# A change to a kernel

A Trainium2 kernel in raw Bass. Each change is traced through the code before it is run; then its result is given, and at the end why.

## The inputs

From the reference program:

~~~python
D_MODEL = 1024
BATCH = 1
SEQ = 2048
DEPTH = 1
DEC_BATCH = 8
DEC_SEQ = 8
PAST_LEN = 16384
PAGE_SIZE = 128
MIX_W = D_MODEL
N_HEADS_ATT = 8
N_KV_HEADS = 2
HEAD_DIM_ATT = 64
GQA_GROUP = N_HEADS_ATT // N_KV_HEADS
ATT_W = N_HEADS_ATT * HEAD_DIM_ATT
WINDOW = 128
ATT_BLOCK = WINDOW
NUM_BUCKETS = 32
MAX_DISTANCE = 128
N_HEADS_MLSTM = 4
DV_MLSTM = (MIX_W - ATT_W) // N_HEADS_MLSTM
DK_MLSTM = DV_MLSTM // 2
MLSTM_W = N_HEADS_MLSTM * DV_MLSTM
MLSTM_CHUNK = 64
D_FF = 4 * D_MODEL
EPS = 1e-6
SPLIT_SIZES = (ATT_W, N_KV_HEADS * HEAD_DIM_ATT, N_KV_HEADS * HEAD_DIM_ATT,
               N_HEADS_MLSTM * DK_MLSTM, N_HEADS_MLSTM * DK_MLSTM, MLSTM_W, MLSTM_W,
               2 * N_HEADS_MLSTM)
IN_COLS = sum(SPLIT_SIZES)
kernel_name = 'hymba_swa_sink_mlstm_decode_step'
_drawn_inputs = setup_inputs
def setup_inputs(seed: int = 0) -> dict:
    key = jax.random.key(seed)
    ks = jax.random.split(key, 24)
    f32 = jnp.float32
    nrm = lambda k, shape, scale: scale * jax.random.normal(k, shape, f32)
    win_cache = min(WINDOW, PAST_LEN)
    return {
        'x_prompt': nrm(ks[0], (BATCH, SEQ, D_MODEL), 1.0),
        'x_sample': nrm(ks[1], (DEC_BATCH, DEC_SEQ, D_MODEL), 1.0),
        'cache_k_win': nrm(ks[2], (DEPTH, DEC_BATCH, win_cache, N_KV_HEADS, HEAD_DIM_ATT), 1.0),
        'cache_v_win': nrm(ks[3], (DEPTH, DEC_BATCH, win_cache, N_KV_HEADS, HEAD_DIM_ATT), 1.0),
        'state_C': nrm(ks[4], (DEPTH, DEC_BATCH, N_HEADS_MLSTM, DK_MLSTM, DV_MLSTM), 0.3),
        'state_n': nrm(ks[5], (DEPTH, DEC_BATCH, N_HEADS_MLSTM, DK_MLSTM), 0.3),
        'state_m': 1.0 + nrm(ks[6], (DEPTH, DEC_BATCH, N_HEADS_MLSTM), 0.5),
        'rel_bias': nrm(ks[7], (NUM_BUCKETS, N_HEADS_ATT), 0.5),
        'norm_mix': 1.0 + nrm(ks[8], (DEPTH, D_MODEL), 0.02),
        'w_in': nrm(ks[9], (DEPTH, D_MODEL, IN_COLS), D_MODEL ** -0.5),
        'b_gates': jnp.concatenate([nrm(ks[10], (DEPTH, N_HEADS_MLSTM), 0.1),
                                    3.0 + nrm(ks[11], (DEPTH, N_HEADS_MLSTM), 0.1)], axis=-1),
        'attn_sinks': nrm(ks[12], (DEPTH, N_HEADS_ATT), 0.5),
        'norm_attn_out': 1.0 + nrm(ks[13], (DEPTH, ATT_W), 0.02),
        'norm_mlstm_out': 1.0 + nrm(ks[14], (DEPTH, MLSTM_W), 0.02),
        'w_out': nrm(ks[15], (DEPTH, MIX_W, D_MODEL), MIX_W ** -0.5),
        'norm_mlp': 1.0 + nrm(ks[16], (DEPTH, D_MODEL), 0.02),
        'w_up': nrm(ks[17], (DEPTH, D_MODEL, D_FF), D_MODEL ** -0.5),
        'w_down': nrm(ks[18], (DEPTH, D_FF, D_MODEL), D_FF ** -0.5),
        'norm_final': 1.0 + nrm(ks[19], (D_MODEL,), 0.02),
    }
def setup_inputs(seed=0):
    import zlib
    import numpy as np
    out = dict(_drawn_inputs(seed))
    spreads = {}
    factors = {'attn_sinks': 8.0,
     'norm_attn_out': 5.334,
     'norm_mlstm_out': 5.588,
     'norm_mlp': 3.784,
     'norm_final': 2.839}
    for name, (base, spread) in spreads.items():
        noise = np.random.default_rng([zlib.crc32(name.encode()), seed]).standard_normal(out[name].shape)
        drawn = base * np.exp(spread * noise) if base else spread * noise
        out[name] = __import__('jax').numpy.asarray(drawn.astype(out[name].dtype))
    for name, factor in factors.items():
        out[name] = (out[name] * factor).astype(out[name].dtype)
    return out
~~~

## The kernel

This version passes the check below. Parts that the changes do not touch are left out, as marked.

~~~python
import math
from contextlib import ExitStack
import concourse.bass as bass
from concourse import mybir
F32 = mybir.dt.float32
F32R = mybir.dt.float32r
ALU = mybir.AluOpType
ACT = mybir.ActivationFunctionType
AX_X = mybir.AxisListType.X
P = 128
D = 1024
KT = D // P
SEQ = 2048
DECB, DECT = 8, 8
NS = DECB * DECT
H, KVH, DH = 8, 2, 64
GQ = H // KVH
WIN = 128
HM, DK, DV = 4, 64, 128
FF = 4 * D
NBUCKET = 32
EPS = 1e-6
LEAST = -3e38
MASKED = -1e30
C_QA, C_KA, C_VA, C_QM, C_KM, C_VM = 0, 512, 640, 768, 1024, 1280
C_END = 2312
NQ = 4
TQ = SEQ // NQ
BLK = TQ // P
TMAX = TQ + NS
FM_TILES = [(0, 1), (2, 3), (4,), (5, 6), (7,), (8,)]
FM_COLS = [C_QA, C_QA + 256, C_KA, C_QM, C_KM, C_KM + P]
N_FM = 9
TMW = 290
N_TM, N_OP, OPW = 4, 4, 256
FC = 512
NC = FF // FC
U_F, U_T, U_O, U_M = 0, 6, 10, 14
UNITS = U_M + 4 * NC
PIECES = 2 * UNITS
RAW = 2
UNIT_BUFS = 2
WMAX = KT * TMW
def unit_of(u):
    if u < U_T:
        return "F", u, P * len(FM_TILES[u])
    if u < U_O:
        return "T", u - U_T, TMW
    if u < U_M:
        return "O", u - U_O, OPW
    return "M", u - U_M, 256
def dmas_of(u):
    return 2 if u == U_T else 1
LANDED, _n = [], [0] * RAW
for _p in range(PIECES):
    _n[_p % RAW] += dmas_of(_p // 2)
    LANDED.append(_n[_p % RAW])
LANDED_PER = list(_n)
S_IN = 16 * (1 + 16 + 3 + 4 + 32)
PER_VEC, PER_ACT = 124, 12
class Signal:
    def __init__(self, sem, per, first=0):
        self.sem, self.per, self.first = sem, per, first
        self.n = 0
    newest = None
    def by(self, ins, k=1):
        ins.then_inc(self.sem, k)
        self.n += k
        Signal.newest = (self, self.n)
        return self.n
    @staticmethod
    def settle(eng, q):
        sig, n = Signal.newest
        sig.wait(eng, q, n)
    def wait(self, eng, q, n):
        v = q * self.per + n + self.first
        if isinstance(v, int) and v <= 0:
            return
        eng.wait_ge(self.sem, v)
def tokens_of(last):
    if last:
        return TMAX, [(j, P) for j in range(BLK)] + [(BLK, NS)], [(0, TMAX // 2), (TMAX // 2, TMAX // 2)]
    return TQ, [(j, P) for j in range(BLK)], [(0, TQ)]
MLP_HEAD = [("U", 0)]
MLP_BODY = 3
MLP_TAIL = [("U", NC - 1), ("D", NC - 2), ("D", NC - 1)]
def hymba_layer(nc, x_prompt, x_sample, cache_k_win, cache_v_win, state_C, state_n, state_m, rel_bias,
# ... lines 88 to 92 left out
    with ctx:
        def sb(name, shape, dt=F32, where=ctx):
            return where.enter_context(nc.sbuf_tensor(name, shape, dt))
        raw = [sb(f"w_raw{s}", [P, WMAX // 2]) for s in range(RAW)]
        w_hi = [sb(f"w_hi{b}", [P, WMAX], F32R) for b in range(UNIT_BUFS)]
        w_lo = [sb(f"w_lo{b}", [P, WMAX], F32R) for b in range(UNIT_BUFS)]
# ... lines 99 to 115 left out
        PT = sb("PT", [P, 4, 4 * P])
        st = sb("st", [P, 160])
# ... lines 118 to 133 left out
        DT = sb("DT", [P, HM, P], where=phase)
        ST = sb("ST", [P, HM, P], where=phase)
# ... lines 136 to 150 left out
        def flat(t):
            return t[(slice(None),) * len(t.shape)].rearrange("p a b c -> p (a b c)" if len(t.shape) == 4 else "p a b -> p (a b)")
# ... lines 153 to 156 left out
        s_bias = flat(bias)[:, 0:768].rearrange("p (n k) -> p n k", n=4)
        ckT = flat(bias)[:, 1024:2048].rearrange("p (b c) -> p b c", b=DECB)
        qIm = flat(bias0).rearrange("p (b i t) -> p b i t", b=DECB, i=2)
        Cs = vm[:, 0:BLK, :, :].rearrange("p j h e -> p (j h) e")
        omf = flat(om)
        cv = omf[:, 0:1024].rearrange("p (b c) -> p b c", b=DECB)
        qs = omf[:, 1024:1280].rearrange("p (b h t) -> p b h t", b=DECB, h=GQ)
        osn = omf[:, 1280:1536]
        osg = omf[:, 1536:1792].rearrange("p (h t) -> p h t", h=GQ)
        smask = omf[0:NS, 1792:1984].rearrange("p (n t) -> p n t", n=3)
        ofseq = omf[0:NS, 1984:1992]
        zs = slice(TQ, TMAX)
        ps = [ctx.enter_context(nc.psum_tensor(f"ps{b}", [P, 512], F32)) for b in range(8)]
        bias_dram = nc.dram_tensor("bias_rows", [H, P, 3 * P], F32, kind="Internal").ap()
        def signal(name, per, first=0):
            return Signal(ctx.enter_context(nc.semaphore(name)), per, first)
        const_in = signal("const_in", 0)
        setup = signal("setup", 0)
        bias_row = signal("bias_row", 0)
        bias_sb = signal("bias_sb", 0)
        bias_out = signal("bias_out", 0)
        bias_in = signal("bias_in", 0)
        w_landed = [signal(f"w_landed{s}", 16 * LANDED_PER[s]) for s in range(RAW)]
        w_high = signal("w_high", PIECES)
        w_split = signal("w_split", PIECES, RAW)
        x_in = [signal(f"x_in{j}", 16 * (j < BLK)) for j in range(BLK + 1)]
        ssq = signal("ssq", 3 * BLK)
        var = signal("var", 3 + 2 * BLK)
        guess = signal("guess", 3 + 2 * BLK)
        normed = signal("normed", 2 * BLK)
        turned = signal("turned", 4 * BLK)
        gained = signal("gained", 6 * BLK)
        high = signal("high", 6 * BLK)
        split = signal("split", 6 * BLK)
        fm_out, fm_read = signal("fm_out", N_FM), signal("fm_read", N_FM)
        swapped = signal("swapped", 32)
        tm_out, tm_read = signal("tm_out", 4 * BLK), signal("tm_read", 4 * BLK)
        op_out, op_read = signal("op_out", 4 * BLK), signal("op_read", 4 * BLK)
        up_out, up_read = signal("up_out", 4 * NC), signal("up_read", 4 * NC)
        u_sq = signal("u_sq", 4 * NC)
        u_high, u_split = signal("u_high", 4 * NC), signal("u_split", 4 * NC)
        dn_out, dn_read = signal("dn_out", 2 * BLK * NC), signal("dn_read", 2 * BLK * NC)
        y_made = signal("y_made", BLK)
        y_out = [signal(f"y_out{j}", 16 * 2) for j in range(2)]
        fin_out = signal("fin_out", 0)
        f_abs, l_one, lf_ok = signal("f_abs", 1), signal("l_one", 1), signal("lf_ok", 1)
        g_rows, r_rows, g_cols, c_cols = signal("g_rows", 1), signal("r_rows", 1), signal("g_cols", 1), signal("c_cols", 3)
        sc_out, sc_read = signal("sc_out", 2 * BLK), signal("sc_read", H * BLK)
        negmax, sumexp, es_arg, es_ok = signal("negmax", BLK), signal("sumexp", H * BLK), signal("es_arg", BLK), signal("es_ok", BLK)
        p_ok = signal("p_ok", H * BLK)
        pt_out, pt_vec, pt_act = signal("pt_out", 4 * BLK), signal("pt_vec", 2 * BLK), signal("pt_act", 2 * BLK)
        o_out, o_sq, o_sum, o_ss = signal("o_out", BLK), signal("o_sq", BLK), signal("o_sum", BLK), signal("o_ss", BLK)
        m_out, m_add, ib_ok, d_ok = signal("m_out", BLK), signal("m_add", BLK), signal("ib_ok", BLK), signal("d_ok", BLK)
        s_out, s_ok = signal("s_out", BLK), signal("s_ok", BLK)
        k_out, kw_ok = signal("k_out", BLK), signal("kw_ok", BLK)
        qi_ok, n_out, n_read = signal("qi_ok", BLK), signal("n_out", BLK), signal("n_read", BLK)
        c_out, c_ok = signal("c_out", BLK), signal("c_ok", BLK)
        e_o = signal("e_o", BLK)
        h_ok, h_sq, hn_ok, h_out = signal("h_ok", BLK), signal("h_sq", BLK), signal("hn_ok", BLK), signal("h_out", BLK)
        carried = signal("carried", 2)
        (s_in, s_bias0, s_abs, s_lone, s_lf, s_rows, s_rowsok, s_rrows, s_cols, s_ccols, s_kout, s_kok, s_qin, s_sout, s_nmax, s_sum,
         s_esa, s_esok, s_mout, s_ib, s_dadd, s_d, s_tout, s_k2, s_st, s_q, s_kw, s_eo, s_h, s_hsq, s_hn, s_hout,
         s_p_ok, s_ptout, s_ptv, s_pta, s_o, s_os, s_on, s_osq, s_osum, s_oss, s_kwm, s_c, s_cok, s_new, s_res, s_nst) = (
            signal("s_" + n, 0) for n in (
                "in bias0 abs lone lf rows rowsok rrows cols ccols kout kok qin sout nmax sum "
                "esa esok mout ib dadd d tout k2 st q kw eo h hsq hn hout "
                "p_ok ptout ptv pta o os on osq osum oss kwm c cok new res nst").split())
        bias_ps, setup0, bias0_ok, vec_end = signal("bias_ps", 0), signal("setup0", 0), signal("bias0_ok", 1), signal("vec_end", 0)
        kwin_ps, kwin_ok = signal("kwin_ps", 0), signal("kwin_ok", 0)
        vec = signal("vec", PER_VEC)
        act = signal("act", PER_ACT)
        bucket = bias[0:NBUCKET + 1, 0:2, :].rearrange("p a b -> p (a b)")[:, 0:3 * P]
        bias_by_distance = bias[0:H, 2:4, :].rearrange("p a b -> p (a b)")[:, 0:3 * P]
        rel_rows = bias[0:NBUCKET + 1, 4, 0:H]
        def unit_shape(u):
            kind, i, w = unit_of(u)
            return (4, 512) if kind == "M" and mlp_unit(i)[0] == "D" else (KT, w)
        def mlp_unit(m):
            order = MLP_HEAD + [(k, c) for i in range(MLP_BODY) for k, c in (("U", 2 * i + 1), ("D", 2 * i), ("U", 2 * i + 2), ("D", 2 * i + 1))] + MLP_TAIL
            kind, c = order[m // 2]
            return kind, c, m % 2
        every = [v for v in locals().values() if isinstance(v, Signal)]
        chunk_parity = {}
        kinds = MLP_HEAD + [(k, c) for i in range(MLP_BODY) for k, c in (("U", 2 * i + 1), ("D", 2 * i), ("U", 2 * i + 2), ("D", 2 * i + 1))] + MLP_TAIL
        for n, (kind, c) in enumerate(kinds):
            chunk_parity[U_M + 2 * n] = chunk_parity[U_M + 2 * n + 1] = c % 2
        block = ctx.enter_context(nc.Block())
        @block.sync
        def _(sp):
            for dst, src in ((square[:, :, :], c_square),                              (bias[0:NBUCKET, 4, 0:H], rel_bias), (bucket, c_bucket),
                             (g_final[:, :], norm_final.partition_broadcast(P)),
                             (sink[:, :], attn_sinks[0, :].partition_broadcast(P)),
                             (bgate[:, :], b_gates[0, :].partition_broadcast(P))):
                sp.dma_start(dst, src).then_inc(const_in.sem, 16)
            with nc.allow_non_contiguous_dma("a few gains, one element a row"):
                for dst, g in ((gains[:, 0, :], norm_mix), (gains[:, 2, :], norm_mlp), (gains[:, 1, 0:4], norm_attn_out), (gains[:, 1, 4:8], norm_mlstm_out)):
                    sp.dma_start(dst, g[0, :].rearrange("(k p) -> p k", p=P)).then_inc(const_in.sem, 16)
            def load(q, p, src, shift=0):
                s = p % RAW
                w_split.wait(sp, q, p + 1 - RAW + shift)
                n = src.shape[1] * src.shape[2]
                dst = raw[s][:, 0:n].rearrange("p (a b) -> p a b", b=src.shape[2])
                sp.dma_start(dst, src).then_inc(w_landed[s].sem, 16)
            def mlp_piece(q, p, kind, c, half, k, shift=0):
                if kind == "U":
                    src = w_up[0, k * 512:(k + 1) * 512, bass.ds(c * FC + half * 256, 256)].rearrange("(a p) n -> p a n", p=P)
                else:
                    src = w_down[0, bass.ds(c * FC + k * 256, 256), half * 512:(half + 1) * 512].rearrange("(a p) n -> p a n", p=P)
                load(q, p, src, shift)
            def quarter(q):
                for u in range(U_M):
                    kind, i, w = unit_of(u)
                    for k in range(2):
                        p = 2 * u + k
                        r = slice(k * 512, (k + 1) * 512)
                        if kind == "F":
                            src = w_in[0, r, FM_COLS[i]:FM_COLS[i] + w]
                        elif kind == "O":
                            src = w_out[0, r, i * OPW:(i + 1) * OPW]
                        elif i:
                            c = C_VM + i * TMW - P
                            src = w_in[0, r, c:c + TMW]
                        else:
                            s = p % RAW
                            w_split.wait(sp, q, p + 1 - RAW)
                            dst = raw[s][:, 0:4 * TMW].rearrange("p (a b) -> p a b", b=TMW)
                            for a, b, c in ((0, P, C_VA), (P, TMW, C_VM)):
                                sp.dma_start(dst[:, :, a:b], w_in[0, r, c:c + b - a].rearrange("(a p) n -> p a n", p=P)).then_inc(w_landed[s].sem, 16)
                            continue
                        load(q, p, src.rearrange("(a p) n -> p a n", p=P))
                p = 2 * U_M
                for m in range(2):
                    for k in range(2):
                        mlp_piece(q, p, "U", 0, m, k)
                        p += 1
                with sp.Fori(0, MLP_BODY) as i:
                    at = p
                    for kind, c in (("U", 2 * i + 1), ("D", 2 * i), ("U", 2 * i + 2), ("D", 2 * i + 1)):
                        for half in range(2):
                            for k in range(2):
                                mlp_piece(q, at, kind, c, half, k, 16 * i)
                                at += 1
                p += 16 * MLP_BODY
                for kind, c in MLP_TAIL:
                    for half in range(2):
                        for k in range(2):
                            mlp_piece(q, p, kind, c, half, k)
                            p += 1
# ... lines 305 to 307 left out
        def unit_used(eng, q, last, u, i):
            T, tiles, splits = tokens_of(last)
            NT, NN = len(tiles), len(splits)
# ... lines 311 to 317 left out
            else:
                kind, c, half = mlp_unit(n)
                if kind == "U":
                    up_out.wait(eng, q, 4 * NN * c + 2 * NN * (half + 1) + 8 * NN * i)
                else:
                    dn_out.wait(eng, q, 2 * NT * c + NT * (half + 1) + 4 * NT * i)
        def split_act(eng, q, last, u, k, i=0):
            p = 2 * u + k
            n = split_len(u)
            w_landed[p % RAW].wait(eng, q, 16 * LANDED[p] + 16 * 16 // RAW * i)
            if k == 0:
                before = u - UNIT_BUFS
                if u == 0 and not (isinstance(q, int) and q == 0):
                    unit_used(eng, q - 1, last, UNITS - 2, 0)
                elif u == 1:
                    dn_out.wait(eng, q, 0)
                elif before == U_M + 1 and not isinstance(i, int):
                    unit_used(eng, q, last, before, 0)
                    dn_out.wait(eng, q, 4 * len(tokens_of(last)[1]) * i)
                elif u > 1:
                    unit_used(eng, q, last, before, i)
            b = u % UNIT_BUFS
            w_high.by(eng.activation(w_hi[b][:, k * n:(k + 1) * n], raw[p % RAW][:, 0:n], ACT.Copy))
        def split_vec(eng, q, u, k, i=0):
            p = 2 * u + k
            n = split_len(u)
            b = u % UNIT_BUFS
            w_high.wait(eng, q, p + 1 + 16 * i)
            w_split.by(eng.tensor_tensor(w_lo[b][:, k * n:(k + 1) * n], raw[p % RAW][:, 0:n],
                                         w_hi[b][:, k * n:(k + 1) * n].bitcast(F32), ALU.subtract))
        def split_len(u):
            a, b = unit_shape(u)
            return a * b // 2
        def mlp_walk(eng, q, last, step):
            u = U_M
            for kind, c in MLP_HEAD:
                for half in range(2):
                    step(kind, c, half, u, 0)
                    u += 1
            with eng.Fori(0, MLP_BODY) as i:
                v = u
                for kind, c in (("U", 2 * i + 1), ("D", 2 * i), ("U", 2 * i + 2), ("D", 2 * i + 1)):
                    for half in range(2):
                        step(kind, c, half, v, i)
                        v += 1
            u += 8 * MLP_BODY
            for kind, c in MLP_TAIL:
                for half in range(2):
                    step(kind, c, half, u, 0)
                    u += 1
        def count_check(*names):
            for sig in names:
                assert sig.n == sig.per, (sig.sem.name, sig.n, sig.per)
            for sig in names:
                sig.n = 0
        def y_tile(j):
            return wide[:, 4 * (j % 2):4 * (j % 2) + 4, :].rearrange("p a b -> p (a b)")
        def xn_tile(j):
            return y_tile(j)
        def score_at(h):
            return 2 * (h % 2) + h // GQ, (h // 2) % 2 * 2 * P
        def turned_at(b):
            return b // 2 + 2 * (b % 2)
        def tmp_tile(n):
            return PT[:, n % 2, :]
        @block.gpsimd
        def _(pool):
            pool.wait_ge(bias_sb.sem, 1)
            pool.dma_start(bias_dram, bias_by_distance.unsqueeze(1).broadcast_to([H, P, 3 * P])).then_inc(bias_out.sem, 16)
            setup0.by(pool.memset(bias0[:, :, :], MASKED))
            pool.wait_ge(bias_out.sem, 16)
            for h in range(H):
# ... lines 390 to 399 left out
            QL = NQ - 1
            c_ok.wait(pool, QL, BLK)
            h_ok.wait(pool, QL, BLK)
            pt_out.wait(pool, QL, 4 * BLK)
            s_bias0.by(pool.memset(s_bias, MASKED))
            pool.dma_start(ck, cache_k_win[0].rearrange("b w g d -> w b (g d)")).then_inc(s_in.sem, 16)
            pool.dma_start(cv, cache_v_win[0].rearrange("b w g d -> w b (g d)")).then_inc(s_in.sem, 16)
            pool.dma_start(omf[0:NS, 1792:1992], c_sample).then_inc(s_in.sem, 16)
            with nc.allow_non_contiguous_dma("n, and short rows of the bias"):
# ... lines 409 to 430 left out
                for par in range(2):
                    rs = slice(par * DK, (par + 1) * DK)
                    pool.dma_start(C_sample[0].rearrange("b h d e -> (b h) d e").rearrange("(n g) d e -> g d n e", g=2)[par], Cs[rs, :, 0:DV]).then_inc(s_res.sem, 16)
                    pool.dma_start(n_sample[0].rearrange("b h d -> (b h) d").rearrange("(n g) d -> g d n", g=2)[par], Cs[rs, :, DV]).then_inc(s_res.sem, 16)
            vec_end.wait(pool, 0, 1)
            with nc.allow_non_contiguous_dma("a few state values"):
                for par in range(2):
# ... lines 438 to 444 left out
            pool.wait_ge(s_res.sem, 16 * 4)
            y_out[0].wait(pool, NQ - 1, 16 * 3)
            y_out[1].wait(pool, NQ - 1, 16 * 2)
        @block.scalar
        def _(eng):
            def exp(out, in_, **kw):
                return eng.activation(out, in_, ACT.Exp, **kw)
            def guess_rsqrt(q, n, v, y):
                var.wait(eng, q, n)
                t = act.by(eng.activation(y, v, ACT.Ln))
                act.wait(eng, q, t)
                guess.by(exp(y, y, scale=-0.5))
            def high_part(q, n, dst, src):
                gained.wait(eng, q, n)
                high.by(eng.activation(dst, src, ACT.Copy))
            def norm(q, tiles, base, which):
                NT = len(tiles)
                for j, R in tiles:
                    if which == 0:
                        x_in[j].wait(eng, q, 16)
                    elif which == 1:
                        op_read.wait(eng, q, 4 * NT)
                    else:
                        dn_read.wait(eng, q, 2 * NC * NT)
                    ssq.wait(eng, q, NT * which + j)
                    ssq.by(eng.activation(PT[0:R, 2:4, :].rearrange("p a b -> p (a b)"), x1[0:R, j, :], ACT.Square, accum_out=st[0:R, j:j + 1]))
                guess_rsqrt(q, which + 1 + (2 * NT if which else 0), st[:, 8:8 + BLK + 1], st[:, 16:16 + BLK + 1])
                if which == 2:
                    return
                for m in range(2 * NT):
                    j, R = tiles[m // 2]
                    k = 4 * (m % 2)
                    high_part(q, base + m + 1, a_hi[:, k:k + 4, j * P:j * P + R], tmp_tile(m)[:, 0:4 * R].rearrange("p (k t) -> p k t", k=4))
            def quarter(q, last):
                T, tiles, splits = tokens_of(last)
                NT, NN = len(tiles), len(splits)
                for sig in every:
                    sig.n = 0
                for j, R in tiles:
                    src = x_sample.rearrange("b t d -> (b t) d") if j == BLK else x_prompt[0, bass.ds(q * TQ + j * P, P), :]
                    y_made.wait(eng, q, 0)
                    eng.dma_start(x1[0:R, j, :], src).then_inc(x_in[j].sem, 16)
                up_out.wait(eng, q, 0)
                norm(q, tiles, 0, 0)
                dn_out.wait(eng, q, 0)
                o = 0
                for u in range(U_T):
# ... lines 492 to 517 left out
                for j in range(BLK):
# ... lines 519 to 541 left out
                    for b in (2, 3):
                        pt_out.wait(eng, q, 4 * j + b + 1)
                        pt_act.by(eng.activation(PT[:, b, :], ps[turned_at(b)][:, :], ACT.Copy))
                    o_out.wait(eng, q, j + 1)
                    o_sq.by(eng.activation(osq[:, :], ps[7][:, :], ACT.Square))
# ... lines 547 to 552 left out
                if not last:
                    bias0_ok.by(eng.activation(bias0[:, :, :], bias[:, :, 0:P], ACT.Copy))
                    carried.by(eng.activation(kk[:, :, 0:P], kk[:, :, TQ:TQ + P], ACT.Copy))
                    carried.by(eng.activation(vv[:, 0, :], vv[:, BLK, :], ACT.Copy))
                for u in range(U_O, U_M):
                    split_act(eng, q, last, u + 1, 0)
                    split_act(eng, q, last, u + 1, 1)
                norm(q, tiles, 4 * NT, 1)
                def step(kind, c, half, u, i):
# ... lines 562 to 565 left out
                    if kind == "U":
                        b = chunk_parity[u]
                        if not (isinstance(c, int) and c < 2):
                            dn_out.wait(eng, q, 2 * NT * (c - 1))
                        for t in range(2):
                            for s, (off, w) in enumerate(splits):
                                l = (half * 2 + t) * NN + s
                                o = 4 * NN * c + l
                                up_out.wait(eng, q, o + 1)
                                if not (isinstance(c, int) and c == 0 and l < 2):
                                    u_sq.wait(eng, q, o - 1)
                                    u_high.wait(eng, q, o - 1)
                                up_read.by(eng.activation(relu[:, l % 2, 0:w], ps[l % 4][:, 0:w], ACT.Relu))
                                up_read.wait(eng, q, o + 1)
                                u_high.by(eng.activation(u_hi[b][:, half * 2 + t, off:off + w], relu[:, l % 2, 0:w], ACT.Square))
                    if not end:
# ... lines 582 to 584 left out
                for j, R in tiles:
                    dst = y_sample.rearrange("b t d -> (b t) d") if j == BLK else y_prompt[0, bass.ds(q * TQ + j * P, P), :]
                    y_made.wait(eng, q, j + 1)
                    eng.dma_start(dst, y_tile(j)[0:R, :]).then_inc(y_out[j % 2].sem, 16)
            def sample_act():
                q, NT, cs, j = NQ - 1, BLK + 1, zs, BLK
# ... lines 591 to 615 left out
                for h in range(HM):
                    ins = exp(DT[0:NS, h, 0:NS], DT[0:NS, h, 0:NS], bias=cols[0:NS, 1, 0, h:h + 1])
                s_d.by(ins)
                s_nmax.wait(eng, 0, 1)
                for n in range(4):
                    s_sum.by(exp(s_p[:, n, :], s_p[:, n, :], bias=st[:, 64 + n:65 + n], accum_out=st[:, 72 + n:73 + n]))
                s_esa.wait(eng, 0, 1)
                s_esok.by(exp(st[:, 80:84], st[:, 80:84]))
                s_eo.by(exp(og[0:NS, :, :].rearrange("p h e -> p (h e)"), om[0:NS, BLK, :], scale=-1.0))
                s_ptout.wait(eng, 0, 2)
                pv = ps[1][:, :].rearrange("p (n k) -> p n k", n=2)
                eng.activation(s_pt[:, 2:4, 0:P], pv[:, :, 0:P], ACT.Copy)
                s_pta.by(eng.activation(s_pt[0:NS, 2:4, P:2 * P], pv[0:NS, :, P:2 * P], ACT.Copy))
                s_h.wait(eng, 0, 1)
                s_hsq.by(eng.activation(og[0:NS, :, :], hm[0:NS, :, :], ACT.Square))
                s_os.wait(eng, 0, 1)
                for h in range(H):
                    g, par = h // GQ, h % 2
                    eng.dma_start(osn[par * DH:(par + 1) * DH, (h // 2) * NS:(h // 2 + 1) * NS], osg[g * DH:(g + 1) * DH, h % GQ, :]).then_inc(s_on.sem, 16)
                s_on.wait(eng, 0, 16 * H)
                s_osq.by(eng.activation(osq[:, 0:4 * NS], osn[:, :], ACT.Square))
                high_part(q, 2 * NT + 2 * j + 1, a_hi[:, 0:4, cs], ogain[:, 0:4 * NS].rearrange("p (k t) -> p k t", k=4))
                guess_rsqrt(q, 1 + 2 * j + 1, st[0:NS, 96:97], st[0:NS, 97:98])
                guess_rsqrt(q, 1 + 2 * j + 2, st[0:NS, 104:108], st[0:NS, 108:112])
                high_part(q, 2 * NT + 2 * j + 2, a_hi[:, 4:8, cs], ogain[:, 0:4 * NS].rearrange("p (k t) -> p k t", k=4))
                s_res.wait(eng, 0, 16 * 4)
            split_act(eng, 0, False, 0, 0)
            split_act(eng, 0, False, 0, 1)
            with eng.Fori(0, NQ - 1) as q:
                quarter(q, False)
            count_check(act)
            quarter(NQ - 1, True)
        @block.vector
        def _(eng):
            def then(ins, q):
                vec.wait(eng, q, vec.by(ins))
            def tt(out, a, b, op):
                return eng.tensor_tensor(out, a, b, op)
            def refine(q, n, v, y, out, tmp):
                guess.wait(eng, q, n)
                then(tt(tmp, y, y, ALU.mult), q)
                then(tt(tmp, tmp, v, ALU.mult), q)
                then(eng.tensor_scalar(tmp, tmp, -0.5, 1.5, ALU.mult, ALU.add), q)
                then(tt(out, y, tmp, ALU.mult), q)
            def low_part(q, n, dst, src, hi):
                high.wait(eng, q, n)
                split.by(tt(dst, src, hi.bitcast(F32), ALU.subtract))
            def norm(q, tiles, base, which):
                NT = len(tiles)
                ssq.wait(eng, q, NT * (which + 1))
                var.by(eng.tensor_scalar(st[:, 8:8 + BLK + 1], st[:, 0:BLK + 1], 1.0 / D, EPS, ALU.mult, ALU.add))
                n = which + 1 + (2 * NT if which else 0)
                var.wait(eng, q, n)
                refine(q, n, st[:, 8:8 + BLK + 1], st[:, 16:16 + BLK + 1], st[:, 132:132 + BLK + 1], st[:, 140:140 + BLK + 1])
                if which == 2:
                    for j, R in tiles:
                        y_out[j % 2].wait(eng, q, 16 * (j // 2))
                        y_made.by(eng.scalar_tensor_tensor(y_tile(j)[0:R, :], x1[0:R, j, :], st[0:R, 132 + j:133 + j], g_final[0:R, :], ALU.mult, ALU.mult))
                    return
                def rows_normed(j, R):
                    if j >= 2:
                        turned.wait(eng, q, (2 * NT if which else 0) + 2 * (j - 1))
                    normed.by(eng.tensor_scalar(xn_tile(j)[0:R, :], x1[0:R, j, :], st[0:R, 132 + j:133 + j], None, ALU.mult))
                def low(m):
                    j, R = tiles[m // 2]
                    k = 4 * (m % 2)
                    s = slice(j * P, j * P + R)
                    low_part(q, base + m + 1, a_lo[:, k:k + 4, s], tmp_tile(m)[:, 0:4 * R].rearrange("p (k t) -> p k t", k=4), a_hi[:, k:k + 4, s])
                if which == 0:
                    y_out[0].wait(eng, q, 0)
                    y_out[1].wait(eng, q, 0)
                rows_normed(*tiles[0])
                rows_normed(*tiles[1])
                for m in range(2 * NT):
                    j, R = tiles[m // 2]
                    k = 4 * (m % 2)
                    turned.wait(eng, q, (2 * NT if which else 0) + m + 1)
                    b = 4 + m % 4
                    gain = gains[:, 2 if which else 0, k:k + 4].unsqueeze(2).broadcast_to([P, 4, R])
                    if m >= 2:
                        split.wait(eng, q, base + m - 1)
                    gained.by(tt(tmp_tile(m)[:, 0:4 * R].rearrange("p (k t) -> p k t", k=4), ps[b][:, 0:4 * R].rearrange("p (k t) -> p k t", k=4), gain, ALU.mult))
                    if m:
                        low(m - 1)
                    if m % 2 and m // 2 + 2 < NT:
                        rows_normed(*tiles[m // 2 + 2])
                low(2 * NT - 1)
            def tm_parts(i):
                a, b = i * TMW, (i + 1) * TMW
                ends = [(0, P, lambda j, s: vv[:, j + 1, s])]
                for h in range(HM):
                    ends.append((P * (h + 1), P * (h + 2), lambda j, s, h=h: vm[:, j, h, s]))
                ends += [(640, 1152, lambda j, s: om[:, j, s]), (1152, 1160, lambda j, s: gz[:, j, s])]
                for lo, hi, dst in ends:
                    if max(a, lo) < min(b, hi):
                        yield max(a, lo) - a, min(b, hi) - a, slice(max(a, lo) - lo, min(b, hi) - lo), dst
# ... lines 712 to 729 left out
            def stabilise(q, n, w, before, buffers, rel, out, ready):
                Mrow, grow, brow, _ = buffers
                then(tt(Mrow, Mrow, before, ALU.max), q)
                then(tt(rel, before, Mrow, ALU.subtract), q)
                then(eng.scalar_tensor_tensor(out(0), Mrow, -1.0, brow, ALU.mult, ALU.subtract), q)
                then(tt(out(32), grow, before, ALU.subtract), q)
                ready.by(tt(out(64), grow, Mrow[:, :, w - 1:w].broadcast_to([HM, n, w]), ALU.subtract))
            def prompt_gates(q):
                buffers = (Mrow, grow, brow, Mswap)
                gates(q, P, slice(0, BLK), BLK, P, buffers, f_abs, l_one, lf_ok, g_rows)
                then(eng.tensor_copy(mp[:, 0:1], mp[:, BLK:BLK + 1]), q)
                for j in range(BLK):
                    then(eng.scalar_tensor_tensor(mp[:, j + 1:j + 2], Mrow[:, j, P - 1:P], mp[:, j:j + 1], brow[:, j, P - 1:P], ALU.max, ALU.add), q)
                stabilise(q, BLK, P, mp[:, 0:BLK].unsqueeze(2).broadcast_to([HM, BLK, P]), buffers, Mrel[:, :, :], lambda r: rows[r:r + HM, :, :], r_rows)
# ... lines 744 to 837 left out
            def mix_block(q, NT, j):
                cs = slice(j * P, (j + 1) * P)
                if j:
                    pt_out.wait(eng, q, 4 * j)
                for h in range(H):
                    if h % GQ == 0:
# ... lines 844 to 876 left out
                n_out.wait(eng, q, j + 1)
                c_out.wait(eng, q, j + 1)
                for i in range(2):
                    ins = eng.scalar_tensor_tensor(Cst[:, i, :], Cst[:, i, :], ib[:, i, P - 1:P], ps[6][:, i * (DV + 1):(i + 1) * (DV + 1)], ALU.mult, ALU.add)
                c_ok.by(ins)
                num = [ps[4 + b][:, 0:2 * (DV + 1)].rearrange("p (h e) -> p h e", h=2) for b in range(2)]
                for b in range(2):
# ... lines 884 to 894 left out
                for b in range(2):
                    pt_out.wait(eng, q, 4 * j + b + 1)
                    if j and b == 0:
                        o_out.wait(eng, q, j)
                    pt_vec.by(eng.tensor_copy(PT[:, b, :], ps[turned_at(b)][:, :]))
                h_sq.wait(eng, q, j + 1)
                then(eng.tensor_reduce(st[:, 100:104], og[:, :, :], AX_X, ALU.add), q)
# ... lines 902 to 922 left out
            def quarter(q, last):
                T, tiles, splits = tokens_of(last)
                NT, NN = len(tiles), len(splits)
                for sig in every:
                    sig.n = 0
                norm(q, tiles, 0, 0)
                for u in range(U_T):
                    split_vec(eng, q, u + 1, 0)
                    split_vec(eng, q, u + 1, 1)
                dn_out.wait(eng, q, 0)
                then(eng.memset(vm[:, :, :, DV], 1.0), q)
                o = 0
# ... lines 935 to 945 left out
                prompt_gates(q)
                bias0_ok.wait(eng, q, 0)
                for j in range(BLK):
                    mix_block(q, NT, j)
# ... lines 950 to 965 left out
                def step(kind, c, half, u, i):
# ... lines 967 to 970 left out
                    if kind == "U":
                        b = chunk_parity[u]
                        def low(l, o, t, off, w):
                            u_high.wait(eng, q, o + 1)
                            u_split.by(tt(u_lo[b][:, half * 2 + t, off:off + w], usq[:, l % 2, 0:w], u_hi[b][:, half * 2 + t, off:off + w].bitcast(F32), ALU.subtract))
                        for t in range(2):
                            for s, (off, w) in enumerate(splits):
                                l = (half * 2 + t) * NN + s
                                o = 4 * NN * c + l
                                up_read.wait(eng, q, o + 1)
                                if not (isinstance(c, int) and c == 0 and l < 2):
                                    u_split.wait(eng, q, o - 1)
                                u_sq.by(tt(usq[:, l % 2, 0:w], relu[:, l % 2, 0:w], relu[:, l % 2, 0:w], ALU.mult))
                                u_sq.wait(eng, q, o + 1)
                                low(l, o, t, off, w)
                            if t == 0 and not end:
                                split_vec(eng, nq, nu, 1, i)
                    else:
                        dn_read.wait(eng, q, 2 * NT * c)
                        for n, (j, R) in enumerate(tiles):
                            o = 2 * NT * c + half * NT + n
                            dn_out.wait(eng, q, o + 1)
                            xs = x1[0:R, j, half * 512:half * 512 + 512]
                            dn_read.by(tt(xs, xs, ps[4 + n % 4][0:R, :], ALU.add))
                            if n == 1 and not end:
                                split_vec(eng, nq, nu, 1, i)
                mlp_walk(eng, q, last, step)
                norm(q, tiles, 0, 2)
            for t, v in ((mp, 0.0), (Cst, 0.0), (kk, 0.0), (vv, 0.0), (rows, 0.0), (st, 1.0), (gz, 0.0)):
                setup.by(eng.memset(t[(slice(None),) * len(t.shape)], v))
            const_in.wait(eng, 0, 16 * 10)
            setup.by(eng.tensor_scalar(nsink[:, :], sink[:, :], -1.0, None, ALU.mult))
            setup.by(eng.memset(bias[NBUCKET:NBUCKET + 1, 4, 0:H], MASKED))
            bias_ps.wait(eng, 0, 1)
            bias_sb.by(eng.tensor_copy(bias_by_distance, ps[0][0:H, 0:3 * P]))
            setup.wait(eng, 0, 9)
            bias_in.wait(eng, 0, 16 * H)
            setup0.wait(eng, 0, 1)
            eng.sem_inc(w_split.sem, RAW)
            split_vec(eng, 0, 0, 0)
            split_vec(eng, 0, 0, 1)
            with eng.Fori(0, NQ - 1) as q:
                quarter(q, False)
            count_check(vec)
            quarter(NQ - 1, True)
            vec_end.by(eng.tensor_copy(st[:, 150:151], st[:, 151:152]))
        @block.tensor
        def _(eng):
            def gemm(out, lhs, rhs, ks):
                last = ks[-1]
                for k in ks:
                    (lh, ll), (rh, rl) = lhs(k), rhs(k)
                    eng.matmul(out, lh, rh, start=(k == ks[0]), stop=False)
                    eng.matmul(out, lh, rl, start=False, stop=False)
                    ins = eng.matmul(out, ll, rh, start=False, stop=(k == last))
                return ins
            def w_at(u, k, a, n):
                b, w = u % UNIT_BUFS, unit_shape(u)[1]
                s = slice(k * w + a, k * w + a + n)
                return w_hi[b][:, s], w_lo[b][:, s]
            def a_at(k, off, n):
                return a_hi[:, k, off:off + n], a_lo[:, k, off:off + n]
            def unit_ready(q, u, i=0):
                w_split.wait(eng, q, 2 * (u + 1) + 16 * i)
            def turn(q, tiles, which):
                NT = len(tiles)
# ... lines 1037 to 1048 left out
            def mix_block(q, NT, j):
                cs = slice(j * P, (j + 1) * P)
                pt_vec.wait(eng, q, 2 * j)
                pt_act.wait(eng, q, 2 * j)
                if j:
                    var.wait(eng, q, 1 + 2 * j)
# ... lines 1055 to 1072 left out
                if j:
                    c_ok.wait(eng, q, j)
                else:
                    c_cols.wait(eng, q, 3)
# ... lines 1077 to 1080 left out
                s_ok.wait(eng, q, j + 1)
                c_ok.wait(eng, q, j)
                for h in range(HM):
                    i, par = h // 2, h % 2
# ... lines 1085 to 1090 left out
                for h in range(HM):
                    i, par = h // 2, h % 2
                    ins = eng.matmul(ps[6][par * DK:(par + 1) * DK, i * (DV + 1):(i + 1) * (DV + 1)], kw[:, h, :], vm[:, j, h, :], start=True, stop=True)
                c_out.by(ins)
                for b in range(4):
                    g, half = b // 2, b % 2
                    p_ok.wait(eng, q, H * j + GQ * (g + 1))
                    for hh in range(GQ):
                        ins = eng.transpose(ps[turned_at(b)][:, hh * P:(hh + 1) * P], wide[:, GQ * g + hh, half * P:(half + 1) * P], ident[:, :])
                    pt_out.by(ins)
                pt_vec.wait(eng, q, 2 * j + 2)
                pt_act.wait(eng, q, 2 * j + 2)
                for g in range(KVH):
                    for par in range(2):
# ... lines 1105 to 1114 left out
            def sample_pe():
                q, NT = NQ - 1, BLK + 1
                s_in.wait(eng, 0, S_IN)
                s_lf.wait(eng, 0, 1)
                c_ok.wait(eng, q, BLK)
                pt_vec.wait(eng, q, 2 * BLK)
                var.wait(eng, q, 1 + 2 * BLK)
                gained.wait(eng, q, 2 * NT + 2 * BLK)
# ... lines 1123 to 1203 left out
            def quarter(q, last):
                T, tiles, splits = tokens_of(last)
                NT, NN = len(tiles), len(splits)
                for sig in every:
                    sig.n = 0
                dn_read.wait(eng, q, 0)
                turn(q, tiles, 0)
                up_read.wait(eng, q, 0)
                o = 0
                for u in range(U_T):
# ... lines 1214 to 1243 left out
                swapped.wait(eng, q, 32)
                carried.wait(eng, q, 0)
                for j in range(BLK):
                    mix_block(q, NT, j)
                if last:
                    sample_pe()
                    var.wait(eng, q, 2 * NT)
                    kwin_ps.by(eng.transpose(ps[6][:, 0:P], kk[:, 0, TQ:TQ + P], ident[:, :]))
                pt_vec.wait(eng, q, 2 * BLK)
                var.wait(eng, q, 1 + 2 * NT)
                split.wait(eng, q, 4 * NT)
# ... lines 1255 to 1265 left out
                    kwin_ok.wait(eng, 0, 1)
                turn(q, tiles, 1)
                op_read.wait(eng, q, 4 * NT)
                def step(kind, c, half, u, i):
                    unit_ready(q, u, i)
                    b = chunk_parity[u]
                    if kind == "U":
                        for t in range(2):
                            for s, (off, w) in enumerate(splits):
                                l = (half * 2 + t) * NN + s
                                o = 4 * NN * c + l
                                if not (isinstance(c, int) and c == 0 and l < 4):
                                    up_read.wait(eng, q, o - 3)
                                ins = gemm(ps[l % 4][:, 0:w], lambda k: w_at(u, k, t * P, P), lambda k: a_at(k, off, w), range(KT))
                                up_out.by(ins)
                    else:
                        u_split.wait(eng, q, 4 * NN * (c + 1))
                        for n, (j, R) in enumerate(tiles):
                            o = 2 * NT * c + half * NT + n
                            if n < 4 and half == 0:
                                dn_read.wait(eng, q, 2 * NT * c)
                            else:
                                dn_read.wait(eng, q, o - (4 if n >= 4 else NT + n - (n + 4 if n + 4 < NT else n)) + 1)
                            ins = gemm(ps[4 + n % 4][0:R, :], lambda k: (u_hi[b][:, k, j * P:j * P + R], u_lo[b][:, k, j * P:j * P + R]), lambda k: w_at(u, k, 0, 512), range(4))
                            dn_out.by(ins)
                mlp_walk(eng, q, last, step)
            const_in.wait(eng, 0, 16 * 10)
            setup.wait(eng, 0, 9)
            bias_ps.by(eng.matmul(ps[0][0:H, 0:3 * P], rel_rows, bucket, start=True, stop=True))
            bias_sb.wait(eng, 0, 1)
            with eng.Fori(0, NQ - 1) as q:
                quarter(q, False)
            quarter(NQ - 1, True)
_INS = ['x_prompt', 'x_sample', 'cache_k_win', 'cache_v_win', 'state_C', 'state_n', 'state_m', 'rel_bias',
        'norm_mix', 'w_in', 'b_gates', 'attn_sinks', 'norm_attn_out', 'norm_mlstm_out', 'w_out', 'norm_mlp',
        'w_up', 'w_down', 'norm_final']
_OUTS = [(1, SEQ, D), (DECB, DECT, D), (1, 1, WIN, KVH, DH), (1, 1, WIN, KVH, DH), (1, 1, HM, DK, DV),
         (1, 1, HM, DK), (1, 1, HM), (1, DECB, WIN, KVH, DH), (1, DECB, WIN, KVH, DH),
         (1, DECB, HM, DK, DV), (1, DECB, HM, DK), (1, DECB, HM)]
def constants():
    import numpy as np
    i = np.arange(P)
    square = np.zeros((P, 5, P), np.float32)
    square[:, 0] = i[:, None] == i[None, :]
    square[:, 1] = i[:, None] <= i[None, :]
    square[:, 2] = -square[:, 1]
    square[:, 3] = np.where(i[:, None] <= i[None, :], 0.0, MASKED)
    square[:, 4] = 1.0
    bucket = np.zeros((NBUCKET + 1, 3 * P), np.float32)
    exact = NBUCKET // 2
    for n in range(3 * P):
        d = 2 * P - 1 - n
        if not 0 <= d <= WIN:
# ... lines 1319 to 1333 left out
def kernel(**inputs):
# ... lines 1335 to 1340 left out
    for name, a in [(n, inputs[n]) for n in _INS] + list(constants().items()):
        a = _np.ascontiguousarray(a)
        arrays[f"in_{name}_dram"] = a
        args.append(nc.dram_tensor(f"in_{name}_dram", a.shape, _mybir.dt.from_np(a.dtype), kind="ExternalInput").ap())
    for i, shape in enumerate(_OUTS):
        args.append(nc.dram_tensor(f"out_{i}_dram", shape, F32, kind="ExternalOutput").ap())
# ... lines 1347 to 1350 left out
~~~

## The check

Each version is built for the chip and then run in the instruction-level simulator with its race detector on. The run must end, and the outputs must be finite and agree with the reference within bounds. A version can fail by a data race, a semaphore race, a deadlock, NaN or inf, wrong values, a read of memory that it has not written, or a refusal by the build. The simulator fills memory that was never written with NaN and refuses most reads of bytes that still belong to an earlier tile.

## Change 1, to the kernel above

~~~diff
--- before.py
+++ after.py
@@ -180,7 +180,7 @@
         w_high = signal("w_high", PIECES)
         w_split = signal("w_split", PIECES, RAW)
         x_in = [signal(f"x_in{j}", 16 * (j < BLK)) for j in range(BLK + 1)]
-        ssq = signal("ssq", 3 * BLK)
+        ssq = signal("ssq", 3 * BLK, 1)
         var = signal("var", 3 + 2 * BLK)
         guess = signal("guess", 3 + 2 * BLK)
         normed = signal("normed", 2 * BLK)
@@ -192,28 +192,28 @@
         swapped = signal("swapped", 32)
         tm_out, tm_read = signal("tm_out", 4 * BLK), signal("tm_read", 4 * BLK)
         op_out, op_read = signal("op_out", 4 * BLK), signal("op_read", 4 * BLK)
-        up_out, up_read = signal("up_out", 4 * NC), signal("up_read", 4 * NC)
+        up_out, up_read = signal("up_out", 4 * NC, 1), signal("up_read", 4 * NC, 1)
         u_sq = signal("u_sq", 4 * NC)
         u_high, u_split = signal("u_high", 4 * NC), signal("u_split", 4 * NC)
-        dn_out, dn_read = signal("dn_out", 2 * BLK * NC), signal("dn_read", 2 * BLK * NC)
-        y_made = signal("y_made", BLK)
-        y_out = [signal(f"y_out{j}", 16 * 2) for j in range(2)]
+        dn_out, dn_read = signal("dn_out", 2 * BLK * NC, 1), signal("dn_read", 2 * BLK * NC, 1)
+        y_made = signal("y_made", BLK, 1)
+        y_out = [signal(f"y_out{j}", 16 * 2, 1) for j in range(2)]
         fin_out = signal("fin_out", 0)
         f_abs, l_one, lf_ok = signal("f_abs", 1), signal("l_one", 1), signal("lf_ok", 1)
         g_rows, r_rows, g_cols, c_cols = signal("g_rows", 1), signal("r_rows", 1), signal("g_cols", 1), signal("c_cols", 3)
         sc_out, sc_read = signal("sc_out", 2 * BLK), signal("sc_read", H * BLK)
         negmax, sumexp, es_arg, es_ok = signal("negmax", BLK), signal("sumexp", H * BLK), signal("es_arg", BLK), signal("es_ok", BLK)
         p_ok = signal("p_ok", H * BLK)
-        pt_out, pt_vec, pt_act = signal("pt_out", 4 * BLK), signal("pt_vec", 2 * BLK), signal("pt_act", 2 * BLK)
+        pt_out, pt_vec, pt_act = signal("pt_out", 4 * BLK), signal("pt_vec", 2 * BLK, 1), signal("pt_act", 2 * BLK, 1)
         o_out, o_sq, o_sum, o_ss = signal("o_out", BLK), signal("o_sq", BLK), signal("o_sum", BLK), signal("o_ss", BLK)
         m_out, m_add, ib_ok, d_ok = signal("m_out", BLK), signal("m_add", BLK), signal("ib_ok", BLK), signal("d_ok", BLK)
         s_out, s_ok = signal("s_out", BLK), signal("s_ok", BLK)
         k_out, kw_ok = signal("k_out", BLK), signal("kw_ok", BLK)
         qi_ok, n_out, n_read = signal("qi_ok", BLK), signal("n_out", BLK), signal("n_read", BLK)
-        c_out, c_ok = signal("c_out", BLK), signal("c_ok", BLK)
+        c_out, c_ok = signal("c_out", BLK), signal("c_ok", BLK, 1)
         e_o = signal("e_o", BLK)
         h_ok, h_sq, hn_ok, h_out = signal("h_ok", BLK), signal("h_sq", BLK), signal("hn_ok", BLK), signal("h_out", BLK)
-        carried = signal("carried", 2)
+        carried = signal("carried", 2, 1)
         (s_in, s_bias0, s_abs, s_lone, s_lf, s_rows, s_rowsok, s_rrows, s_cols, s_ccols, s_kout, s_kok, s_qin, s_sout, s_nmax, s_sum,
          s_esa, s_esok, s_mout, s_ib, s_dadd, s_d, s_tout, s_k2, s_st, s_q, s_kw, s_eo, s_h, s_hsq, s_hn, s_hout,
          s_p_ok, s_ptout, s_ptv, s_pta, s_o, s_os, s_on, s_osq, s_osum, s_oss, s_kwm, s_c, s_cok, s_new, s_res, s_nst) = (
@@ -221,7 +221,7 @@
                 "in bias0 abs lone lf rows rowsok rrows cols ccols kout kok qin sout nmax sum "
                 "esa esok mout ib dadd d tout k2 st q kw eo h hsq hn hout "
                 "p_ok ptout ptv pta o os on osq osum oss kwm c cok new res nst").split())
-        bias_ps, setup0, bias0_ok, vec_end = signal("bias_ps", 0), signal("setup0", 0), signal("bias0_ok", 1), signal("vec_end", 0)
+        bias_ps, setup0, bias0_ok, vec_end = signal("bias_ps", 0), signal("setup0", 0), signal("bias0_ok", 1, 1), signal("vec_end", 0)
         kwin_ps, kwin_ok = signal("kwin_ps", 0), signal("kwin_ok", 0)
         vec = signal("vec", PER_VEC)
         act = signal("act", PER_ACT)
@@ -241,6 +241,9 @@
         for n, (kind, c) in enumerate(kinds):
             chunk_parity[U_M + 2 * n] = chunk_parity[U_M + 2 * n + 1] = c % 2
         block = ctx.enter_context(nc.Block())
+        def give_first(eng, *signals):
+            for sig in signals:
+                eng.sem_inc(sig.sem, sig.first)
         @block.sync
         def _(sp):
             for dst, src in ((square[:, :, :], c_square),                              (bias[0:NBUCKET, 4, 0:H], rel_bias), (bucket, c_bucket),
@@ -639,8 +642,10 @@
                 guess_rsqrt(q, 1 + 2 * j + 2, st[0:NS, 104:108], st[0:NS, 108:112])
                 high_part(q, 2 * NT + 2 * j + 2, a_hi[:, 4:8, cs], ogain[:, 0:4 * NS].rearrange("p (k t) -> p k t", k=4))
                 s_res.wait(eng, 0, 16 * 4)
+            give_first(eng, ssq, up_read, pt_act, carried, bias0_ok, *y_out)
             split_act(eng, 0, False, 0, 0)
             split_act(eng, 0, False, 0, 1)
+            setup.wait(eng, 0, 9)
             with eng.Fori(0, NQ - 1) as q:
                 quarter(q, False)
             count_check(act)
@@ -996,6 +1001,7 @@
                                 split_vec(eng, nq, nu, 1, i)
                 mlp_walk(eng, q, last, step)
                 norm(q, tiles, 0, 2)
+            give_first(eng, w_split, dn_read, y_made, pt_vec, c_ok)
             for t, v in ((mp, 0.0), (Cst, 0.0), (kk, 0.0), (vv, 0.0), (rows, 0.0), (st, 1.0), (gz, 0.0)):
                 setup.by(eng.memset(t[(slice(None),) * len(t.shape)], v))
             const_in.wait(eng, 0, 16 * 10)
@@ -1006,7 +1012,6 @@
             setup.wait(eng, 0, 9)
             bias_in.wait(eng, 0, 16 * H)
             setup0.wait(eng, 0, 1)
-            eng.sem_inc(w_split.sem, RAW)
             split_vec(eng, 0, 0, 0)
             split_vec(eng, 0, 0, 1)
             with eng.Fori(0, NQ - 1) as q:
@@ -1289,6 +1294,7 @@
                             ins = gemm(ps[4 + n % 4][0:R, :], lambda k: (u_hi[b][:, k, j * P:j * P + R], u_lo[b][:, k, j * P:j * P + R]), lambda k: w_at(u, k, 0, 512), range(4))
                             dn_out.by(ins)
                 mlp_walk(eng, q, last, step)
+            give_first(eng, up_out, dn_out)
             const_in.wait(eng, 0, 16 * 10)
             setup.wait(eng, 0, 9)
             bias_ps.by(eng.matmul(ps[0][0:H, 0:3 * P], rel_rows, bucket, start=True, stop=True))
~~~

### Trace

1. Hunks in order.
- `ssq` gets first value 1.
- `up_out`, `up_read`, `dn_out`, `dn_read`, `y_made`, both `y_out`, `pt_vec`, `pt_act`, `c_ok` and `carried` get first value 1.
- `bias0_ok` gets first value 1.
- `give_first(eng, *signals)` is added; it issues `eng.sem_inc(sig.sem, sig.first)`.
- Scalar: `give_first` over ssq, up_read, pt_act, carried, bias0_ok and both y_out, placed before the first `split_act`; `setup.wait(eng, 0, 9)` is added before the loop.
- Vector: `give_first` over w_split, dn_read, y_made, pt_vec, c_ok, placed before the memsets; the later `eng.sem_inc(w_split.sem, RAW)` is removed.
- Tensor: `give_first(eng, up_out, dn_out)` comes before `const_in.wait`.
- No buffer, bank or shape changes.

2. Is every raised signal also given? The raised ones are ssq, up_out, up_read, dn_out, dn_read, y_made, y_out[0], y_out[1], pt_vec, pt_act, c_ok, carried and bias0_ok, thirteen in all. Scalar gives seven: ssq, up_read, pt_act, carried, bias0_ok and two y_out. Vector gives dn_read, y_made, pt_vec and c_ok. Tensor gives up_out and dn_out. The total is thirteen, plus w_split with `first` = RAW = 2, given once because the old line is gone. The lists match.

3. Does each giver also own the later increments? `ssq.by(eng.activation(...))`, `up_read.by(eng.activation(...))`, `pt_act.by`, `carried.by` and `bias0_ok.by` are on scalar. `dn_read.by(tt(...))`, `y_made.by`, `pt_vec.by` and `c_ok.by` are on vector. `up_out.by(ins)` and `dn_out.by(ins)` are on tensor. Each give is the first update its engine issues on that semaphore. A `sem_inc` may run on the sequencer ahead of older engine work, but no older increment of the same semaphore exists, so there is nothing to confuse it with.

4. Values are `q*per + n + first`.
- `bias0_ok`: vector waits for 1, 2, 3 and 4 at q = 0 to 3. Scalar gives 1, then adds one in each of three non-last quarters, reaching 4.
- `carried`: `carried.wait(eng, q, 0)` wants 1, 3, 5, 7; the supply is 1 + 2 per quarter, 7 before the last.
- `c_ok`, tensor: block j at q = 1 wants 4 + j + 1; the supply is 1 + 4 + j once j blocks are done.
- `pt_vec` at q = 0, j = 0 wants 1, the given value; `2*j + 2` at j = 0 wants 3, and two copies bring it from 1 to 3.
- `ssq`, per 12: at q = 0, `which` 0, j = 0 the wait is 1; the vector wait `NT*(which+1)` wants 5 after four squares. At q = 3, `which` 2, NT = 5 it wants 36 + 15 + 1 = 52, and the supply is 1 + 36 + 15.
- `dn_out`, per 64: scalar at q = 0 waits for 1, given at the head of tensor; at q = 1 it waits for 65, exactly 1 + 64.
The shift is uniform in the printed waits, and `Signal.settle` also goes through `wait`. Counts close.

5. Does the early return in `wait` now turn a skipped wait into a blocking one? `split_act(eng, 0, False, 0, ...)` skips its use wait for u = 0. `dn_out.wait(eng, q, 0)` at u = 1 now asks for 1. Tensor gives it before any wait, so no cycle forms. Inside the loop the old waits at q = 0 asked for 0; they now ask for 1 and are met by gives that stand before the waits of each engine's program.

6. `y_out` mixes a scalar `sem_inc` by 1 with DMA increments of 16. Vector at q = 0, j = 0 waits for 1. The j = 0 store can be issued only after `y_made.wait(eng, q, j + 1)`, and vector issues that `y_made` after its y_out wait. So the DMA cannot supply the 1 that is awaited.
At j = 2 vector wants 17, that is the given 1 plus all sixteen of store 0. Store 2 on the same semaphore is issued only after `y_made` for j = 2, so two stores never fill one count together. At q = 1, j = 0 it wants 33 = 1 + 32.
The final Pool waits are 96 + 48 + 1 = 145 and 96 + 32 + 1 = 129. The stores number 6 + 3 = 9 and 6 + 2 = 8, giving 1 + 144 = 145 and 1 + 128 = 129. The sums close.

7. A doubt stays on step 6. The Trainium skill's page "DMA: Bandwidth & Descriptors" advises dedicating a semaphore to DMA, keeping it at 0 at the first DMA use, and waiting for multiples of 16. Here it is 1 at first use and the waits are 16k + 1. In the counting described there the semaphore climbs by relative increments that total 16, so the arithmetic is sound. Whether the build or simulator enforces the zero start is not shown. This remains a risk of type C or H, not a traced failure.

8. What did the late `sem_inc` of w_split protect? Formerly it followed `setup.wait(eng, 0, 9)`, `bias_in.wait` and `setup0.wait`. Sync's first load waits `w_split` at 0 + 0 + 1 - 2 + 2 = 1, and scalar's `split_act` waits that load through `w_landed`. Thus scalar was formerly behind the whole setup.
Now pieces 0 and 1 may load at once. They write `raw[0]` and `raw[1]`, for which no printed setup line names another user. Piece 2 wants w_split 3, which needs vector's `split_vec` for piece 0, still after `bias_in.wait` and `setup0.wait`.

9. Does scalar now race with vector's memset of `st`? In `norm`, scalar writes `accum_out=st[0:R, j:j + 1]`; vector runs `memset` of all of `st` with 1.0. The added `setup.wait(eng, 0, 9)` stands before the loop. Setup increments are seven memsets, the `nsink` op and the `bias` row memset: 9. All nine must be complete, the `st` one included. None of them waits on scalar; vector waits only for const_in, ten DMAs of sync (6 + 4 = 10, 160). The race closes and no deadlock appears.

10. Could scalar touch something guarded by the other two former gates, bias_in (DMA into `bias`) or setup0 (Pool's memset of `bias0`)? Before any vector result scalar can do: x1 loads, the split of unit 0 into `w_hi[0]`, and squares into `PT` and `st`. Then `guess_rsqrt` has `var.wait`, and vector's `var.by` follows `bias_in.wait` and `setup0.wait`. The later `bias0` copy on scalar is behind that. Tensor's `ps[0]` for the bias matmul is read by vector before `bias_sb`, and tensor waits `bias_sb` before the loop. That gate is kept.

11. Loop bookkeeping: `count_check(act)` compares `n` with `per`; `sem_inc` does not touch `n`, and the added wait does not either. `every` resets `n` per quarter only. The left-out lines in `unit_used`, `quarter`, `mix_block` and `sample_vec` may hold waits on raised signals; waits made through `.wait` would shift alike.

12. Weighing: the riskiest new access is scalar's write into `st` now that weight loads are released early; `setup.wait(eng, 0, 9)` on scalar closes it. The remaining exposure is the non-zero start of `y_out` before its DMA increments, where printed ordering is complete but a stricter rule could refuse. The forecast is a pass.

Verdict before the run: it passes the check (chance of passing: 80 in 100).

### Result

The version passed the check.

## Why change 1 passed

A near version failed with a data race:

~~~text
RaceCondition: Single-core race (core 0)
WRITE(st) without proper synchronization with prior op WRITE(st) which is DVE instruction #6, but this WRITE is only synchronized with DVE instructions through #0.
Prior Instruction I-2669 : DVE Memset out=[dt.float32@st_set:[[160, 128], [1, 160]]] mode=Const constant=1065353216  update:S[setup]++1
Current Instruction I-865 : ACT Activation wait:S[ssq]>=R[Activation_tmp_862] out=[dt.float32@PT_set+1024:[[2048, 128], [1, 1024]], dt.float32@st_set:[[160, 128], [1, 1]]] in=[dt.float32@x1_set:[[5120, 128], [1, 1024]], 0, 1, 0] func=ActivationFunctionType.Square  update:S[ssq]++1
~~~

From that version to this one:

~~~diff
--- before.py
+++ after.py
@@ -646,4 +646,5 @@
             split_act(eng, 0, False, 0, 0)
             split_act(eng, 0, False, 0, 1)
+            setup.wait(eng, 0, 9)
             with eng.Fori(0, NQ - 1) as q:
                 quarter(q, False)
~~~

The easiest place to break was the order between Vector's setup memsets and Scalar's first norm. Before the change, `eng.sem_inc(w_split.sem, RAW)` stood after `setup.wait(eng, 0, 9)`. Sync's first load needs `w_split` at 1, and Scalar's `split_act` needs that load, so the whole of Scalar's loop lay behind the memsets. The change moves the grant into `give_first(eng, w_split, ...)` ahead of the memsets, and that chain no longer orders Scalar's first norm after them. Scalar's own `give_first` of `ssq` also meets its first `ssq` wait, so that wait proves nothing about Vector.

The near version differs only by lacking Scalar's `setup.wait(eng, 0, 9)`. Its message names exactly this pair: the DVE Memset I-2669 of the whole `st` with 1.0 (constant 1065353216), and the ACT Square I-865 writing a column of `st` through `accum_out`, synchronized with DVE only through #0. The added wait needs seven memsets plus two further increments, nine in all, so the `st` memset is complete first.

The rule comes from the message and the code: two writes to the same bytes on different engines need a semaphore path, and a grant issued before the write gives none. The offsets themselves balance: thirteen raised signals, thirteen given, plus `w_split`.

The trace in hindsight. Step 9 decided it, with step 8: the early `w_split` grant drops the old gate, and 7 + 2 = 9 `setup` increments restore its `setup` part before Scalar's loop; step 10 covers the `bias_in` and `setup0` parts through `var.wait`. Recounted and correct: 7 + 4 + 2 = 13 gives, the `ssq` wait of 52, the `dn_out` wait of 65, the `y_out` totals 145 and 129, and ten constant DMAs. The pass settles step 7's doubt for the build and simulator only. The Trainium skill's DMA page says a DMA semaphore must be 0 at first use, while `y_out` starts at 1; the effect on a chip is not run. Step 11 rests partly on left-out waits.

To carry over. When a semaphore grant is moved ahead of setup work, list every engine whose start was ordered behind that setup only through the grant, and check that each write it makes to setup-initialised memory has another wait covering the memset.
